# A change to a kernel

A Trainium2 kernel in Tile. Each change is traced through the code before it is run; then its result is given, and at the end why.

## The inputs

From the reference program:

~~~python
D_MODEL = 1024
BATCH = 1
SEQ = 1024
DEPTH = 1
MIX_WIDTH = D_MODEL
GLA_WIDTH = MIX_WIDTH // 2
CONV_WIDTH = MIX_WIDTH - GLA_WIDTH
GLA_HEADS = 4
GLA_DV = GLA_WIDTH // GLA_HEADS
GLA_DK = GLA_DV // 2
GLA_KEY_WIDTH = GLA_HEADS * GLA_DK
GATE_RANK = 16
GATE_TAU = 16.0
CHUNK = 64
CONV_GROUPS = 8
CONV_K = 3
D_FF = 2816
EPS = 1e-6
SPLIT_SIZES = (GLA_KEY_WIDTH,
               GLA_KEY_WIDTH,
               GLA_WIDTH,
               GLA_WIDTH,
               GATE_RANK,
               CONV_WIDTH,
               CONV_WIDTH,
               CONV_WIDTH)
SPLIT_POINTS = tuple(int(v) for v in np.cumsum(SPLIT_SIZES)[:-1])
PROJ_WIDTH = int(sum(SPLIT_SIZES))
kernel_name = "hymba_style_gla_shortconv_macaron"
_drawn_inputs = setup_inputs
def setup_inputs(seed: int = 0) -> dict:
    key = jax.random.key(seed)
    ks = jax.random.split(key, 20)
    f32 = jnp.float32
    def nrm(k, shape, fan_in):
        return jax.random.normal(k, shape, f32) * (fan_in ** -0.5)
    def gain(k, shape):
        return 1.0 + 0.02 * jax.random.normal(k, shape, f32)
    return {
        "x": jax.random.normal(ks[0], (BATCH, SEQ, D_MODEL), f32),
        "ffn1_norm": gain(ks[1], (DEPTH, D_MODEL)),
        "ffn1_w_gate": nrm(ks[2], (DEPTH, D_MODEL, D_FF), D_MODEL),
        "ffn1_w_up": nrm(ks[3], (DEPTH, D_MODEL, D_FF), D_MODEL),
        "ffn1_w_down": nrm(ks[4], (DEPTH, D_FF, D_MODEL), D_FF),
        "mix_norm": gain(ks[5], (DEPTH, D_MODEL)),
        "w_in": nrm(ks[6], (DEPTH, D_MODEL, PROJ_WIDTH), D_MODEL),
        "w_a2": nrm(ks[7], (DEPTH, GATE_RANK, GLA_KEY_WIDTH), GATE_RANK),
        "b_a": 0.01 * jax.random.normal(ks[8], (DEPTH, GLA_KEY_WIDTH), f32),
        "gla_out_norm": gain(ks[9], (DEPTH, GLA_DV)),
        "conv_w": nrm(ks[10], (DEPTH, CONV_K, CONV_WIDTH), CONV_K),
        "w_out": nrm(ks[11], (DEPTH, MIX_WIDTH, D_MODEL), MIX_WIDTH),
        "ffn2_norm": gain(ks[12], (DEPTH, D_MODEL)),
        "ffn2_w_gate": nrm(ks[13], (DEPTH, D_MODEL, D_FF), D_MODEL),
        "ffn2_w_up": nrm(ks[14], (DEPTH, D_MODEL, D_FF), D_MODEL),
        "ffn2_w_down": nrm(ks[15], (DEPTH, D_FF, D_MODEL), D_FF),
        "final_norm": gain(ks[16], (D_MODEL,)),
    }
def setup_inputs(seed=0):
    import zlib
    import numpy as np
    out = dict(_drawn_inputs(seed))
    spreads = {}
    factors = {'ffn1_norm': 4.558,
     'b_a': 23.446,
     'gla_out_norm': 34.388,
     'ffn2_norm': 8.0,
     'final_norm': 8.177}
    for name, (base, spread) in spreads.items():
        noise = np.random.default_rng([zlib.crc32(name.encode()), seed]).standard_normal(out[name].shape)
        drawn = base * np.exp(spread * noise) if base else spread * noise
        out[name] = __import__('jax').numpy.asarray(drawn.astype(out[name].dtype))
    for name, factor in factors.items():
        out[name] = (out[name] * factor).astype(out[name].dtype)
    return out
~~~

## The kernel

This version passes the check below. Lines that stand in the diff are not repeated here, as marked.

~~~python
from contextlib import ExitStack
import numpy as np
import concourse.bass as bass
import concourse.tile as tile
from concourse import mybir
from concourse._compat import with_exitstack
F32 = mybir.dt.float32
F32R = mybir.dt.float32r
I32 = mybir.dt.int32
AF = mybir.ActivationFunctionType
ALU = mybir.AluOpType
P = 128
D = 1024
T = 1024
KT = D // P
NT = T // P
HALF = 512
DFF = 2816
NG = DFF // 256
H = 4
DK = 64
LEVELS = (64, 32, 16, 8, 4, 2, 1)
EPS = 1e-6
TAU = 16.0
GRP = {"q": 0, "k": 1, "g": 2, "u": 4, "b": 6, "c": 8}
@with_exitstack
def trunk(ctx: ExitStack, tc: tile.TileContext, a, out):
    nc = tc.nc
    ctx.enter_context(nc.allow_non_contiguous_dma(reason="small layouts"))
    cp = ctx.enter_context(tc.tile_pool(name="cp", bufs=1))
    xp = ctx.enter_context(tc.tile_pool(name="xp", bufs=1))
    hp = ctx.enter_context(tc.tile_pool(name="hp", bufs=4))
    rp = ctx.enter_context(tc.tile_pool(name="rp", bufs=3))
    wp = ctx.enter_context(tc.tile_pool(name="wp", bufs=8))
    gp = ctx.enter_context(tc.tile_pool(name="gp", bufs=8))
    mp = ctx.enter_context(tc.tile_pool(name="mp", bufs=6))
    sp = ctx.enter_context(tc.tile_pool(name="sp", bufs=2))
    pp = ctx.enter_context(tc.tile_pool(name="pp", bufs=8, space=bass.MemoryType.PSUM))
    uid = [0]
    def nm(s):
        uid[0] += 1
        return f"{s}_{uid[0]}"
    def bank(s):
        return pp.tile([P, 512], F32, tag="ps", name=nm(s))
    def gl(s, dt=F32):
        return gp.tile([P, 1024], dt, tag="g", name=nm(s))
    def md(s, dt=F32):
        return mp.tile([P, 1024], dt, tag="m", name=nm(s))
    xs = []
    for t in range(NT):
        xs.append(xp.tile([P, D], F32, tag=f"x{t}", name=f"x{t}"))
    def load_x(t):
        nc.sync.dma_start(out=xs[t], in_=a["x"][t * P:(t + 1) * P, :])
    def load_gain(name):
        g = md("gain")
        nc.gpsimd.dma_start(out=g, in_=a[name].partition_broadcast(P))
        return g
    ident = cp.tile([P, P], F32, name="ident")
    nc.scalar.dma_start(out=ident, in_=a["ident"])
    nhalf = cp.tile([P, 4], F32, name="nhalf")
    nc.vector.memset(nhalf, -0.5)
    def split(src, hi, lo):
        nc.scalar.copy(hi, src)
        nc.vector.tensor_tensor(lo, src, hi.bitcast(F32), op=ALU.subtract)
    def load_unit(src):
# ... lines 66 to 77 stand in the diff
        r = sp.tile([P, 4], F32, tag="rs", name=nm("rs"))
        nc.gpsimd.tensor_tensor(r[:, :n], ms[:, :n], nhalf[:, :n], op=ALU.pow)
        return r
    def normed(t, gain):
        xn = md("xn")
        ss = sp.tile([P, 4], F32, tag="ss", name=nm("ss"))
        nc.scalar.activation(xn, xs[t], AF.Square, accum_out=ss[:, 0:1])
# ... lines 85 to 94 stand in the diff
            ps = bank("tp")
            for k in range(4):
                kk = 4 * j + k
# ... lines 98 to 112 stand in the diff
        return ps
    def down(t, acts, wds, scale):
        for dh in range(2):
# ... lines 116 to 163 stand in the diff
        ps = bank("alr")
        i = 0
        for k in range(KT):
# ... lines 167 to 311 stand in the diff
            for c in range(2):
                for p in range(2):
# ... lines 314 to 324 stand in the diff
            po = bank("o")
            for p in range(2):
                if not first:
                    o = p * 512 + c * P
                    nc.tensor.matmul(po[:, p * 256:(p + 1) * 256], qi[:, o:o + P], state[:, p, :],
# ... lines 330 to 337 stand in the diff
                for h in range(H):
                    p0, p = DK * (h % 2), h // 2
                    pv = pst[p0:p0 + DK, p * P:(p + 1) * P]
                    nc.tensor.matmul(pv, kt[:, c * 256 + h * DK:c * 256 + (h + 1) * DK],
                                     v[:, h * P:(h + 1) * P], start=True, stop=True)
                for h in range(H):
                    p0, p = DK * (h % 2), h // 2
                    pv = pst[p0:p0 + DK, p * P:(p + 1) * P]
# ... lines 346 to 413 stand in the diff
    nc.vector.memset(ones, 1.0)
    masks = cp.tile([P, len(LEVELS), 64], I32, name="masks")
    nc.scalar.dma_start(out=masks, in_=a["masks"])
    ind = cp.tile([P, 2], F32, name="ind")
    nc.scalar.dma_start(out=ind, in_=a["ind"])
    w_a2 = cp.tile([32, 256], F32, name="w_a2")
    for i in range(2):
        nc.scalar.dma_start(out=w_a2[16 * i:16 * i + 16, :], in_=a["w_a2"])
    b_a = cp.tile([P, 2], F32, name="b_a")
    nc.scalar.dma_start(out=b_a, in_=a["b_a"])
    gon = cp.tile([P, 1], F32, name="gon")
    nc.scalar.dma_start(out=gon, in_=a["gla_out_norm"])
# ... lines 426 to 465 stand in the diff
def _constants():
    j = np.arange(P)[:, None]
    masks = np.zeros((P, len(LEVELS), 64), np.int32)
    for li, s in enumerate(LEVELS):
        i = (np.arange(64) // s) * 2 * s
        masks[:, li, :] = (j >= i[None]) & (j < i[None] + s)
    ind = np.zeros((P, 2), np.float32)
    ind[:DK, 0] = 1
    ind[DK:, 1] = 1
    return {"ident": np.eye(P, dtype=np.float32), "masks": masks, "ind": ind}
def kernel(**inputs):
    import concourse.bacc as bacc
    from concourse.bass_utils import run_bass_kernel_spmd
    i = {k: np.asarray(v) for k, v in inputs.items()}
    w = i["w_in"][0]
    fm = np.concatenate([w[:, 0:512], w[:, 1024:1536], w[:, 1552:3088]], axis=1)
    arr = {
        "x": i["x"].reshape(T, D),
        "ffn1_norm": i["ffn1_norm"].reshape(D),
        "mix_norm": i["mix_norm"].reshape(D),
        "ffn2_norm": i["ffn2_norm"].reshape(D),
        "final_norm": i["final_norm"].reshape(D),
        "ffn1_w_gate": _cut(i["ffn1_w_gate"][0], 4, 256),
        "ffn1_w_up": _cut(i["ffn1_w_up"][0], 4, 256),
        "ffn1_w_down": i["ffn1_w_down"][0],
        "ffn2_w_gate": _cut(i["ffn2_w_gate"][0], 4, 256),
        "ffn2_w_up": _cut(i["ffn2_w_up"][0], 4, 256),
        "ffn2_w_down": i["ffn2_w_down"][0],
        "w_fm": _cut(fm, 4, 256),
        "w_v": _cut(w[:, 512:1024], 2, 512)[0],
        "w_a1": w[:, 1536:1552].reshape(KT, P, 16).transpose(1, 0, 2),
        "w_a2": i["w_a2"][0],
        "b_a": i["b_a"].reshape(2, P).T,
        "gla_out_norm": i["gla_out_norm"].reshape(P, 1),
        "conv_w": i["conv_w"][0].reshape(3, 4, P).transpose(2, 1, 0),
        "w_out": i["w_out"][0],
    }
    arr.update(_constants())
    arr = {k: np.ascontiguousarray(v) for k, v in arr.items()}
    nc = bacc.Bacc("TRN2", target_bir_lowering=False, num_devices=1)
    aps = {k: nc.dram_tensor(f"in_{k}", v.shape, mybir.dt.from_np(v.dtype), kind="ExternalInput").ap()
           for k, v in arr.items()}
    out = nc.dram_tensor("out_0", (T, D), F32, kind="ExternalOutput").ap()
    with tile.TileContext(nc) as tc:
        trunk(tc, aps, out)
    r = run_bass_kernel_spmd(nc, [{f"in_{k}": v for k, v in arr.items()}], core_ids=[0])
    return r.results[0]["out_0"].reshape(i["x"].shape)
~~~

## The check

Each version is built for the chip and then run in the instruction-level simulator with its race detector on. The run must end, and the outputs must be finite and agree with the reference within bounds. A version can fail by a data race, a semaphore race, a deadlock, NaN or inf, wrong values, a read of memory that it has not written, or a refusal by the build. The simulator fills memory that was never written with NaN and refuses most reads of bytes that still belong to an earlier tile. Tile gives a tile its slot at its first write; tiles of one tag take their slots in the order in which the code first writes them, while other ready work may be reordered; a deadlock over slots is found when the kernel is built.

## Change 1, to the kernel above

~~~diff
--- before.py
+++ after.py
@@ -66,12 +66,51 @@
         raw = rp.tile([P, 1024], F32, tag="raw", name=nm("raw"))
         nc.sync.dma_start(out=raw, in_=src)
         return raw
-    def weight(src, pool=None):
-        raw = load_unit(src)
-        mk = pool or (lambda s, dt: wp.tile([P, 1024], dt, tag="w", name=nm(s)))
-        hi, lo = mk("whi", F32R), mk("wlo", F32R)
-        split(raw, hi, lo)
-        return hi, lo
+    todo = list(order(a))
+    ready, used = [], {"w": 0, "g": 0}
+    cap = {"w": 4, "g": 2}
+    wanted = [0]
+    def ahead(n=1):
+        for _ in range(n):
+            if wanted[0] and used["w"] < cap["w"]:
+                wanted[0] -= 1
+                used["w"] += 1
+            if not todo or used[todo[0][0]] >= cap[todo[0][0]]:
+                return
+            tag, src = todo.pop(0)
+            used[tag] += 1
+            raw = load_unit(src)
+            mk = gl if tag == "g" else lambda s, dt: wp.tile([P, 1024], dt, tag="w", name=nm(s))
+            hi, lo = mk("whi", F32R), mk("wlo", F32R)
+            split(raw, hi, lo)
+            ready.append((tag, hi, lo))
+    def take(n):
+        while len(ready) < n:
+            k = len(ready)
+            ahead()
+            assert len(ready) > k
+        us = ready[:n]
+        del ready[:n]
+        return us
+    def retire(us):
+        for u in us:
+            used[u[0]] -= 1
+    clock, later = [0.0], []
+    def spawn(gen, wait=0.0):
+        later.append([clock[0] + wait, gen])
+    def tick(us):
+        ahead()
+        clock[0] += us
+        for e in list(later):
+            if e[0] <= clock[0]:
+                w = next(e[1], None)
+                if w is None:
+                    later.remove(e)
+                else:
+                    e[0] = clock[0] + w
+    def finish():
+        while later:
+            tick(100.0)
     def rstd_of(ss, n, width):
         ms = sp.tile([P, 4], F32, tag="ms", name=nm("ms"))
         nc.vector.tensor_scalar(ms[:, :n], ss[:, :n], 1.0 / width, EPS, op0=ALU.mult, op1=ALU.add)
@@ -85,10 +124,13 @@
         r = rstd_of(ss, 1, D)
         nc.vector.scalar_tensor_tensor(xn, xs[t], r[:, 0:1], gain, op0=ALU.mult, op1=ALU.mult)
         return xn
-    def norm_tile(t, gain, hs):
+    def new_h(hs):
+        hs.append(tuple(hp.tile([P, KT, HALF], F32R, tag="h", name=nm("h")) for _ in range(2)))
+    def norm_tile(t, gain, hs, wait=5.0):
         xn = normed(t, gain)
-        if t % 4 == 0:
-            hs.append(tuple(hp.tile([P, KT, HALF], F32R, tag="h", name=nm("h")) for _ in range(2)))
+        yield wait
+        if len(hs) == t // 4:
+            new_h(hs)
         hi, lo = hs[t // 4]
         c0 = (t % 4) * P
         for j in range(2):
@@ -98,15 +140,14 @@
                 nc.tensor.transpose(ps[:, k * P:(k + 1) * P], xn[:, kk * P:(kk + 1) * P], ident)
             v = ps.rearrange("p (k c) -> p k c", k=4)
             split(v, hi[:, 4 * j:4 * j + 4, c0:c0 + P], lo[:, 4 * j:4 * j + 4, c0:c0 + P])
-    def passes(st, mv):
-        return ((st[0], mv[0]), (st[0], mv[1]), (st[1], mv[0]))
+    PASSES = ((0, 0), (0, 1), (1, 0))
     def proj(units, f, h):
         ps = bank("pj")
         n = 0
         for kh in range(2):
-            w = [u.rearrange("p (k c) -> p k c", k=4) for u in units[kh]]
+            w = [u.rearrange("p (k c) -> p k c", k=4) for u in units[kh][1:]]
             for k in range(4):
-                for i, j in ((0, 0), (0, 1), (1, 0)):
+                for i, j in PASSES:
                     nc.tensor.matmul(ps, w[i][:, k, f * P:(f + 1) * P], h[j][:, 4 * kh + k, :],
                                      start=(n == 0), stop=(n == 23))
                     n += 1
@@ -116,48 +157,54 @@
             ps = bank("dn")
             n, last = 0, 3 * len(acts) - 1
             for (st, wd) in zip(acts, wds):
-                for i, j in ((0, 0), (0, 1), (1, 0)):
-                    nc.tensor.matmul(ps, st[i], wd[j][:, dh * 512:(dh + 1) * 512],
+                for i, j in PASSES:
+                    nc.tensor.matmul(ps, st[i], wd[1 + j][:, dh * 512:(dh + 1) * 512],
                                      start=(n == 0), stop=(n == last))
                     n += 1
             xv = xs[t][:, dh * 512:(dh + 1) * 512]
             nc.vector.scalar_tensor_tensor(xv, ps, scale, xv, op0=ALU.mult, op1=ALU.add)
-    def ffn(wg, wu, wd, hs, after):
-        for g in range(NG):
-            sg, act = {}, {}
-            def gate(n):
-                sg[n] = md("sg")
-                for f in range(2):
-                    ps = proj(ug, f, hs[n])
-                    nc.scalar.activation(sg[n][:, f * 512:(f + 1) * 512], ps, AF.Silu)
-            def up(n):
-                for f in range(2):
-                    ps = proj(uu, f, hs[n])
-                    sv = sg[n][:, f * 512:(f + 1) * 512]
-                    nc.vector.tensor_tensor(sv, ps, sv, op=ALU.mult)
-                act[n] = gl("ahi", F32R), gl("alo", F32R)
-                split(sg[n], *act[n])
-            ug = [weight(wg[g, kh]) for kh in range(2)]
-            if g > 0:
-                gate(0)
-                gate(1)
-            uu = [weight(wu[g, kh]) for kh in range(2)]
-            for n in range(2):
-                if g == 0:
-                    gate(n)
-                up(n)
-            ud = [weight(wd[(2 * g + f) * P:(2 * g + f + 1) * P, :], gl) for f in range(2)]
-            for t in range(NT):
-                n, c = t // 4, (t % 4) * P
-                down(t, [tuple(z[:, f * 512 + c:f * 512 + c + P] for z in act[n]) for f in range(2)], ud, 0.5)
-                if g == NG - 1:
-                    after(t)
-    def group(name, i=0):
-        gi = GRP[name] + i
-        return [weight(a["w_fm"][gi, kh]) for kh in range(2)]
+    def ffn(g, hs, after):
+        sg, act = {}, {}
+        def gate(n):
+            sg[n] = md("sg")
+            for f in range(2):
+                ps = proj(ug, f, hs[n])
+                nc.scalar.activation(sg[n][:, f * 512:(f + 1) * 512], ps, AF.Silu)
+                tick(5.2)
+        def up(n):
+            for f in range(2):
+                ps = proj(uu, f, hs[n])
+                sv = sg[n][:, f * 512:(f + 1) * 512]
+                nc.vector.tensor_tensor(sv, ps, sv, op=ALU.mult)
+                if f == 1:
+                    act[n] = gl("ahi", F32R), gl("alo", F32R)
+                    split(sg[n], *act[n])
+                tick(5.2)
+        ug = take(2)
+        if g > 0:
+            gate(0)
+            gate(1)
+            retire(ug)
+        uu = take(2)
+        for n in range(2):
+            if g == 0:
+                gate(n)
+            up(n)
+        if g == 0:
+            retire(ug)
+        retire(uu)
+        ud = take(2)
+        for t in range(NT):
+            n, c = t // 4, (t % 4) * P
+            down(t, [tuple(z[:, f * 512 + c:f * 512 + c + P] for z in act[n]) for f in range(2)], ud, 0.5)
+            if after is not None:
+                spawn(after(t))
+            tick(2.6)
+        retire(ud)
     def project_decay(h):
-        ra = cp.tile([P, KT, 16], F32, tag="ra", name=nm("ra"))
+        ra = sp.tile([P, KT, 16], F32, tag="cu", name=nm("ra"))
         nc.scalar.dma_start(out=ra, in_=a["w_a1"])
+        assert not wanted[0]
         wa = wp.tile([P, KT, P], F32R, tag="w", name=nm("wa"))
         nc.gpsimd.memset(wa.bitcast(F32), 0.0)
         split(ra, wa[:, :, 0:16], wa[:, :, 16:32])
@@ -167,145 +214,166 @@
             for j in range(2):
                 nc.tensor.matmul(ps, wa[:, k, :], h[j][:, k, :], start=(i == 0), stop=(i == 2 * KT - 1))
                 i += 1
-        al = gl("al")
-        nc.scalar.copy(al[0:32, 0:512], ps[0:32, :])
-        z = gl("z")
+        retire([("w",)])
+        z = gl("b")
+        al = z[0:32, 512:1024]
+        nc.scalar.copy(al, ps[0:32, :])
+        yield z
         for p in range(2):
             pz = bank("z")
-            nc.tensor.matmul(pz, w_a2[:, p * P:(p + 1) * P], al[0:32, 0:512], start=True, stop=True)
+            nc.tensor.matmul(pz, w_a2[:, p * P:(p + 1) * P], al, start=True, stop=True)
             nc.scalar.activation(z[:, p * 512:(p + 1) * 512], pz, AF.Identity, bias=b_a[:, p:p + 1])
         e = gl("e")
         nc.scalar.activation(e, z, AF.Abs)
         nc.scalar.activation(e, e, AF.Exp, scale=-1.0)
         nc.scalar.activation(e, e, AF.Ln, bias=1.0)
-        nc.vector.scalar_tensor_tensor(z, z, 0.0, e, op0=ALU.min, op1=ALU.subtract)
-        b = gl("b")
+        nc.vector.scalar_tensor_tensor(e, z, 0.0, e, op0=ALU.min, op1=ALU.subtract)
         for c in range(8):
             o = slice(c * P, (c + 1) * P)
-            nc.vector.tensor_tensor_scan(b[:, o], ones, z[:, o], 0.0, op0=ALU.mult, op1=ALU.add)
-        return b
+            nc.vector.tensor_tensor_scan(z[:, o], ones, e[:, o], 0.0, op0=ALU.mult, op1=ALU.add)
+        yield z
     def project_fm(name, h):
         dst = gl(name)
-        u = group(name)
+        u = take(2)
         for f in range(2):
             ps = proj(u, f, h)
             if name == "q":
                 nc.scalar.mul(dst[:, f * 512:(f + 1) * 512], ps, DK ** -0.5)
             else:
                 nc.scalar.copy(dst[:, f * 512:(f + 1) * 512], ps)
+            tick(5.2)
+        retire(u)
         return dst
     def project_v(vs, h):
         vs += [md("v") for _ in range(2)]
         pss = [bank("v") for _ in range(4)]
         for kq in range(4):
-            u = weight(a["w_v"][kq])
+            u = take(1)
             for t in range(4):
                 for k in range(2):
                     kk = 2 * kq + k
-                    for i, j in ((0, 0), (0, 1), (1, 0)):
-                        nc.tensor.matmul(pss[t], h[i][:, kk, t * P:(t + 1) * P], u[j][:, k * 512:(k + 1) * 512],
+                    for i, j in PASSES:
+                        nc.tensor.matmul(pss[t], h[i][:, kk, t * P:(t + 1) * P], u[0][1 + j][:, k * 512:(k + 1) * 512],
                                          start=(kk == 0 and i == 0 and j == 0), stop=(kk == KT - 1 and i == 1))
-        for t in range(4):
-            nc.scalar.copy(vs[t // 2][:, (t % 2) * 512:(t % 2 + 1) * 512], pss[t])
+            retire(u)
+            if kq == 3:
+                for t in range(4):
+                    nc.scalar.copy(vs[t // 2][:, (t % 2) * 512:(t % 2 + 1) * 512], pss[t])
+            tick(5.2)
     def project_g(sg, h):
         for i in range(2):
-            u = group("g", i)
+            u = take(2)
             s = md("g")
             for f in range(2):
                 ps = proj(u, f, h)
                 nc.scalar.activation(s[:, f * 512:(f + 1) * 512], ps, AF.Silu)
+                tick(5.2)
+            retire(u)
             sg.append(s)
-            yield
-    def short_conv(zs, h, n):
-        for i in range(2):
-            uc = group("c", i)
-            cu = []
-            for f in range(2):
-                t = sp.tile([P, 514], F32, tag="cu", name=nm("cu"))
-                ps = proj(uc, f, h)
-                nc.scalar.copy(t[:, 2:514], ps)
-                cu.append(t)
-            yield
-            uu = group("u", i)
-            z = md("z")
-            for f in range(2):
-                ft = 2 * i + f
-                ps = proj(uu, f, h)
-                t = cu[f]
-                nc.vector.tensor_tensor(t[:, 2:514], ps, t[:, 2:514], op=ALU.mult)
-                if n == 0:
-                    nc.gpsimd.memset(t[:, 0:2], 0.0)
-                    nc.gpsimd.tensor_copy(carry[:, ft, :], t[:, 512:514])
-                else:
-                    nc.gpsimd.tensor_copy(t[:, 0:2], carry[:, ft, :])
-                zv = z[:, f * 512:(f + 1) * 512]
-                nc.vector.tensor_scalar_mul(zv, t[:, 2:514], conv_w[:, ft, 2:3])
-                for j in (1, 0):
-                    nc.vector.scalar_tensor_tensor(zv, t[:, j:j + 512], conv_w[:, ft, j:j + 1], zv,
-                                                   op0=ALU.mult, op1=ALU.add)
-            yield
-            ub = group("b", i)
-            for f in range(2):
-                ps = proj(ub, f, h)
-                zv = z[:, f * 512:(f + 1) * 512]
-                nc.vector.tensor_tensor(zv, ps, zv, op=ALU.mult)
-            zs.append(z)
-            yield
-    def hsplit(src):
-        hi = hp.tile([P, KT, HALF], F32R, tag="h", name=nm("act"))
-        v = hi.rearrange("p k c -> p (k c)")
-        for i in range(2):
-            split(src[i], v[:, i * 1024:(i + 1) * 1024], v[:, 2048 + i * 1024:2048 + (i + 1) * 1024])
-        return hi
+    def short_conv(z, i, h, n):
+        uc = take(2)
+        cu = []
+        for f in range(2):
+            t = sp.tile([P, 514], F32, tag="cu", name=nm("cu"))
+            ps = proj(uc, f, h)
+            nc.scalar.copy(t[:, 2:514], ps)
+            cu.append(t)
+            tick(5.2)
+        retire(uc)
+        uu = take(2)
+        for f in range(2):
+            ft = 2 * i + f
+            ps = proj(uu, f, h)
+            t = cu[f]
+            nc.vector.tensor_tensor(t[:, 2:514], ps, t[:, 2:514], op=ALU.mult)
+            if n == 0:
+                nc.gpsimd.memset(t[:, 0:2], 0.0)
+                nc.gpsimd.tensor_copy(carry[:, ft, :], t[:, 512:514])
+            else:
+                nc.gpsimd.tensor_copy(t[:, 0:2], carry[:, ft, :])
+            zv = z[:, f * 512:(f + 1) * 512]
+            nc.vector.tensor_scalar_mul(zv, t[:, 2:514], conv_w[:, ft, 2:3])
+            for j in (1, 0):
+                nc.vector.scalar_tensor_tensor(zv, t[:, j:j + 512], conv_w[:, ft, j:j + 1], zv,
+                                               op0=ALU.mult, op1=ALU.add)
+            tick(5.2)
+        retire(uu)
+        ub = take(2)
+        for f in range(2):
+            ps = proj(ub, f, h)
+            zv = z[:, f * 512:(f + 1) * 512]
+            nc.vector.tensor_tensor(zv, ps, zv, op=ALU.mult)
+            tick(5.2)
+        retire(ub)
+    def parts(src, i, hi, lo):
+        split(src[i], hi[i], lo[i])
+    def in_h(name):
+        t = hp.tile([P, 4, 1024], F32R, tag="h", name=nm(name))
+        return [t[:, i, :] for i in range(2)], [t[:, 2 + i, :] for i in range(2)]
     def gla_scores(at, q, k, b):
         at += [gl("at") for _ in range(2)]
         for t in at:
             nc.gpsimd.memset(t, 0.0)
-        for li, s in enumerate(LEVELS):
-            yield
-            nb = 512 // s
-            z = gl("zz")
-            def blk(t):
-                return t.rearrange("p (n s) -> p n s", s=2 * s)
-            zb, bb = blk(z), blk(b)
-            nc.vector.tensor_tensor(zb, bb, bb[:, :, s - 1:s].to_broadcast([P, nb, 2 * s]), op=ALU.subtract)
-            for (lo_, sc, src) in ((0, -1.0, k), (s, 1.0, q)):
-                zv = zb[:, :, lo_:lo_ + s]
-                nc.scalar.activation(zv, zv, AF.Exp, scale=sc / TAU)
-                nc.vector.tensor_tensor(zv, zv, blk(src)[:, :, lo_:lo_ + s], op=ALU.mult)
-            pss = [bank("sc") for _ in range(2)]
-            for m in range(8):
+        zq = gl("zq")
+        nc.gpsimd.memset(zq, 0.0)
+        prev = None
+        for li, s in enumerate(LEVELS + (None,)):
+            if prev is not None:
+                pz, ps_, pli = prev
+                pss = [bank("sc") for _ in range(2)]
+                for m in range(8):
+                    o = (m % 4) * P
+                    nc.tensor.matmul(pss[m // 4][:, o:o + P], pz[:, m * P:(m + 1) * P], zq[:, m * P:(m + 1) * P],
+                                     start=True, stop=True)
+            if s is not None:
+                z = gl("zz")
+                def blk(t):
+                    return t.rearrange("p (n s) -> p n s", s=2 * s)
+                zb, bb = blk(z), blk(b)
+                nc.gpsimd.tensor_tensor(zb, bb, bb[:, :, s - 1:s].to_broadcast([P, 512 // s, 2 * s]),
+                                        op=ALU.subtract)
+                nc.scalar.activation(zb[:, :, 0:s], zb[:, :, 0:s], AF.Exp, scale=-1.0 / TAU)
+                nc.scalar.activation(zb[:, :, s:], zb[:, :, s:], AF.Exp, scale=1.0 / TAU)
+                yield 5.0
+            if prev is not None:
+                for p in range(2):
+                    dst = at[p].rearrange("p (m n s) -> p m n s", m=8, s=2 * ps_)[:, :, :, ps_:]
+                    src = pss[p].rearrange("p (m n s) -> p m n s", m=8, s=ps_)
+                    msk = masks[:, pli:pli + 1, :].to_broadcast([P, 8, 64]).rearrange("p m (n s) -> p m n s", s=ps_)
+                    nc.vector.copy_predicated(dst, msk, src)
+            if s is not None:
+                nc.vector.tensor_tensor(zb[:, :, 0:s], zb[:, :, 0:s], blk(k)[:, :, 0:s], op=ALU.mult)
                 for hh in range(2):
-                    p0, o = DK * hh, (m % 2) * 512 + (m // 2) * P
-                    zc = z[p0:p0 + DK, o:o + P]
-                    rhs = zc.rearrange("p (n s) -> p n s", s=2 * s)[:, :, s:2 * s]
-                    nc.tensor.matmul(pss[hh][:, m * 64:(m + 1) * 64], zc, rhs, start=True, stop=True)
-            for hh in range(2):
-                dst = at[hh].rearrange("p (m n s) -> p m n s", m=8, s=2 * s)[:, :, :, s:2 * s]
-                src = pss[hh].rearrange("p (m n s) -> p m n s", m=8, s=s)
-                msk = masks[:, li:li + 1, :].to_broadcast([P, 8, 64]).rearrange("p m (n s) -> p m n s", s=s)
-                nc.vector.copy_predicated(dst, msk, src)
-    def gla_prepare(q, k, b):
+                    pr = slice(DK * hh, DK * hh + DK)
+                    def second(t):
+                        return t[pr].rearrange("p (m n s) -> p m n s", m=8, s=2 * s)[:, :, :, s:]
+                    dst = zq[pr].rearrange("p (m h n s) -> p m h n s", m=8, h=2, s=s)[:, :, hh]
+                    nc.vector.tensor_tensor(dst, second(z), second(q), op=ALU.mult)
+                prev = (z, s, li)
+                yield 5.0
+    def gla_prepare(r, q, k, b):
+        bc = b.rearrange("p (n s) -> p n s", s=P)
+        dec = sp.tile([P, 8], F32, tag="dec", name=nm("dec"))
+        nc.scalar.activation(dec, bc[:, :, P - 1:P].rearrange("p n s -> p (n s)"), AF.Exp, scale=1.0 / TAU)
+        kd = gl("kd")
+        kc = kd.rearrange("p (n s) -> p n s", s=P)
+        nc.gpsimd.tensor_tensor(kc, bc, bc[:, :, P - 1:P].to_broadcast([P, 8, P]), op=ALU.subtract)
         qk = gl("qk")
         nc.vector.tensor_tensor(qk, q, k, op=ALU.mult)
+        qi = b
+        nc.scalar.activation(qi, b, AF.Exp, scale=1.0 / TAU)
+        yield 5.0
         pd = bank("dg")
         for c in range(4):
             for p in range(2):
                 o = p * 512 + c * P
                 nc.tensor.matmul(pd[:, c * H + 2 * p:c * H + 2 * p + 2], qk[:, o:o + P], ind, start=True, stop=True)
+        nc.scalar.activation(kd, kd, AF.Exp, scale=-1.0 / TAU)
+        nc.vector.tensor_tensor(qi, qi, q, op=ALU.mult)
+        nc.vector.tensor_tensor(kd, kd, k, op=ALU.mult)
         dg = sp.tile([P, 16], F32, tag="dg", name=nm("dg"))
         nc.vector.tensor_copy(dg, pd[:, 0:16])
-        bc = b.rearrange("p (n s) -> p n s", s=P)
-        dec = sp.tile([P, 8], F32, tag="dec", name=nm("dec"))
-        nc.scalar.activation(dec, bc[:, :, P - 1:P].rearrange("p n s -> p (n s)"), AF.Exp, scale=1.0 / TAU)
-        qi = gl("qi")
-        nc.scalar.activation(qi, b, AF.Exp, scale=1.0 / TAU)
-        nc.vector.tensor_tensor(qi, qi, q, op=ALU.mult)
-        kd = gl("kd")
-        kc = kd.rearrange("p (n s) -> p n s", s=P)
-        nc.vector.tensor_tensor(kc, bc, bc[:, :, P - 1:P].to_broadcast([P, 8, P]), op=ALU.subtract)
-        nc.scalar.activation(kd, kd, AF.Exp, scale=-1.0 / TAU)
-        nc.vector.tensor_tensor(kd, kd, k, op=ALU.mult)
+        yield 5.0
         kt = gl("kt")
         for cc in range(2):
             ps = bank("kt")
@@ -314,11 +382,11 @@
                     o = p * 512 + (2 * cc + c) * P
                     nc.tensor.transpose(ps[:, (2 * c + p) * P:(2 * c + p + 1) * P], kd[:, o:o + P], ident)
             nc.scalar.copy(kt[:, cc * 512:(cc + 1) * 512], ps)
-        return dg, dec, qi, kt
+        r += [dg, dec, qi, kt]
+        yield 5.0
     def gla_chunks(os_, n, at, prep, vs):
         dg, dec, qi, kt = prep
         for c in range(4):
-            yield
             v = vs[c // 2][:, (c % 2) * 512:(c % 2 + 1) * 512]
             first = n == 0 and c == 0
             last = n == 1 and c == 3
@@ -330,8 +398,8 @@
                                      start=True, stop=False)
                 for hh in range(2):
                     h = 2 * p + hh
-                    j = (2 * c + p) * P
-                    nc.tensor.matmul(po[:, h * P:(h + 1) * P], at[hh][:, j:j + P], v[:, h * P:(h + 1) * P],
+                    j = (2 * c + hh) * P
+                    nc.tensor.matmul(po[:, h * P:(h + 1) * P], at[p][:, j:j + P], v[:, h * P:(h + 1) * P],
                                      start=first, stop=first or hh == 1)
             if not last:
                 pst = bank("st")
@@ -346,68 +414,97 @@
                     sv = state[p0:p0 + DK, p, (h % 2) * P:(h % 2 + 1) * P]
                     nc.vector.scalar_tensor_tensor(sv, sv, dec[p0:p0 + DK, p * 4 + c:p * 4 + c + 1], pv,
                                                    op0=ALU.mult, op1=ALU.add)
-            ot = gl("o")
-            o = ot[:, 0:512]
+            if c % 2 == 0:
+                os_.append(gl("o"))
+            o = os_[c // 2][:, (c % 2) * 512:(c % 2 + 1) * 512]
             ss = sp.tile([P, 4], F32, tag="ss", name=nm("ss"))
             for h in range(H):
                 hs_ = slice(h * P, (h + 1) * P)
                 nc.vector.scalar_tensor_tensor(o[:, hs_], v[:, hs_], dg[:, c * H + h:c * H + h + 1], po[:, hs_],
                                                op0=ALU.mult, op1=ALU.add)
-                nc.scalar.activation(ot[:, 512 + h * P:512 + (h + 1) * P], o[:, hs_], AF.Square,
-                                     accum_out=ss[:, h:h + 1])
+                nc.scalar.activation(po[:, hs_], o[:, hs_], AF.Square, accum_out=ss[:, h:h + 1])
             r = rstd_of(ss, 4, P)
             ov = o.rearrange("p (h d) -> p h d", h=H)
             nc.vector.tensor_tensor(ov, ov, r.unsqueeze(2).to_broadcast([P, H, P]), op=ALU.mult)
-            os_.append(o)
-    def gla_gate(os_, sg):
-        for c in range(4):
-            pt = bank("ot")
-            for h in range(H):
-                nc.tensor.transpose(pt[:, h * P:(h + 1) * P], os_[c][:, h * P:(h + 1) * P], ident)
-            for i in range(2):
-                sv = sg[i].rearrange("p (h c) -> p h c", h=2)[:, :, c * P:(c + 1) * P]
-                nc.vector.scalar_tensor_tensor(sv, pt[:, i * 256:(i + 1) * 256].rearrange("p (h c) -> p h c", h=2),
-                                               gon[:, 0:1], sv, op0=ALU.mult, op1=ALU.mult)
-        return sg
-    def out_proj(n, part, act):
-        av = act.rearrange("p k c -> p (k c)")
+            yield 5.0
+    def gla_gate(os_, sg, c):
+        pt = bank("ot")
+        for h in range(H):
+            o = (c % 2) * 512 + h * P
+            nc.tensor.transpose(pt[:, h * P:(h + 1) * P], os_[c // 2][:, o:o + P], ident)
         for i in range(2):
-            wo = [weight(a["w_out"][(4 * part + 2 * i + f) * P:(4 * part + 2 * i + f + 1) * P, :]) for f in range(2)]
+            sv = sg[i].rearrange("p (h c) -> p h c", h=2)[:, :, c * P:(c + 1) * P]
+            nc.vector.scalar_tensor_tensor(sv, pt[:, i * 256:(i + 1) * 256].rearrange("p (h c) -> p h c", h=2),
+                                           gon[:, 0:1], sv, op0=ALU.mult, op1=ALU.mult)
+    def out_proj(n, part, act, after=None):
+        for i in range(2):
+            wo = take(2)
             for t in range(4):
                 acts = []
                 for f in range(2):
-                    o = (2 * i + f) * 512 + t * P
-                    acts.append((av[:, o:o + P], av[:, 2048 + o:2048 + o + P]))
+                    o = f * 512 + t * P
+                    acts.append((act[0][i][:, o:o + P], act[1][i][:, o:o + P]))
                 down(4 * n + t, acts, wo, 1.0)
-            yield
-    def mix(n, h):
-        b = project_decay(h)
-        k, q = project_fm("k", h), project_fm("q", h)
-        at, vs, zs, sg, os_ = [], [], [], [], []
-        def attention():
-            yield from gla_scores(at, q, k, b)
-            yield
-            prep = gla_prepare(q, k, b)
-            yield from gla_chunks(os_, n, at, prep, vs)
-        def projections():
-            project_v(vs, h)
-            yield
-            yield from short_conv(zs, h, n)
-            yield from project_g(sg, h)
-        att, pro = attention(), projections()
-        for _ in pro:
-            next(att, None)
-            next(att, None)
-        return att, zs, sg, os_
+                if after is not None and i == 1:
+                    spawn(after(4 * n + t))
+                tick(2.6)
+            retire(wo)
+    def attention(n, r):
+        yield 0.0
+        yield from gla_scores(r["at"], r["q"], r["k"], r["b"])
+        yield from gla_prepare(r["prep"], r["q"], r["k"], r["b"])
+        yield from gla_chunks(r["o"], n, r["at"], r["prep"], r["v"])
+        while len(r["g"]) < 2:
+            yield 0.0
+        for c in range(4):
+            gla_gate(r["o"], r["g"], c)
+            if c % 2:
+                yield 2.6
+        hi, lo = r["room"]()
+        for i in range(2):
+            parts(r["g"], i, hi, lo)
+            if i == 0:
+                yield 2.6
+        r["act"] = hi, lo
+    def conv_parts(r):
+        yield 5.0
+        hi, lo = in_h("z")
+        for i in range(2):
+            parts(r["z"], i, hi, lo)
+            if i == 0:
+                yield 5.0
+        r["zact"] = hi, lo
+    def mix(n, h, front):
+        r = {x: [] for x in ("at", "prep", "v", "z", "g", "o")}
+        def conv(i):
+            r["z"].append(md("z"))
+            short_conv(r["z"][i], i, h, n)
+        if front:
+            wanted[0] = 1
+            conv(0)
+        dec = project_decay(h)
+        next(dec)
+        r["k"] = project_fm("k", h)
+        r["b"] = next(dec)
+        r["q"] = project_fm("q", h)
+        spawn(attention(n, r))
+        project_v(r["v"], h)
+        if not front:
+            conv(0)
+        conv(1)
+        project_g(r["g"], h)
+        return r
     for t in range(4):
         load_x(t)
     gain = load_gain("ffn1_norm")
     hs = []
     for t in range(4):
-        norm_tile(t, gain, hs)
+        spawn(norm_tile(t, gain, hs))
+    finish()
     for t in range(4, NT):
         load_x(t)
-        norm_tile(t, gain, hs)
+        spawn(norm_tile(t, gain, hs))
+    finish()
     state = cp.tile([P, 2, 256], F32, name="state")
     nc.vector.memset(state, 0.0)
     ones = cp.tile([P, P], F32, name="ones")
@@ -426,40 +523,69 @@
     conv_w = cp.tile([P, 4, 3], F32, name="conv_w")
     nc.scalar.dma_start(out=conv_w, in_=a["conv_w"])
     carry = cp.tile([P, 4, 2], F32, name="carry")
-    hm, box = [], {}
-    def after1(t):
+    hm, hf, box = [], [], {}
+    def to_mix(t):
         if t == 0:
             box["gain"] = load_gain("mix_norm")
-        norm_tile(t, box["gain"], hm)
-    ffn(a["ffn1_w_gate"], a["ffn1_w_up"], a["ffn1_w_down"], hs, after1)
-    att, zs, sg, os_ = mix(0, hm[0])
-    for _ in att:
-        pass
-    z0 = hsplit(zs)
-    o0 = hsplit(gla_gate(os_, sg))
-    att, zs, sg, os_ = mix(1, hm[1])
-    z1 = hsplit(zs)
-    for part, act in ((1, z0), (0, o0)):
-        for _ in out_proj(0, part, act):
-            next(att, None)
-    for _ in att:
-        pass
-    gain = load_gain("ffn2_norm")
-    hf = []
-    o1 = hsplit(gla_gate(os_, sg))
+        yield from norm_tile(t, box["gain"], hm)
+    for g in range(NG):
+        if g == NG - 1:
+            wanted[0] = 1
+        ffn(g, hs, to_mix if g == NG - 1 else None)
+    m0 = mix(0, hm[0], False)
+    m0["room"] = lambda: in_h("o")
+    spawn(conv_parts(m0))
+    m1 = mix(1, hm[1], True)
+    m1["room"] = lambda: ([gl("o", F32R) for _ in range(2)], [gl("o", F32R) for _ in range(2)])
+    spawn(conv_parts(m1))
+    out_proj(0, 1, m0["zact"])
+    out_proj(0, 0, m0["act"])
+    def to_ffn2(t):
+        if t == 0:
+            box["gain"] = load_gain("ffn2_norm")
+        yield from norm_tile(t, box["gain"], hf)
     for t in range(4):
-        norm_tile(t, gain, hf)
-    for part, act in ((1, z1), (0, o1)):
-        for _ in out_proj(1, part, act):
-            pass
-    for t in range(4, NT):
-        norm_tile(t, gain, hf)
-    def after2(t):
+        spawn(to_ffn2(t), 5.0 * t)
+    out_proj(1, 1, m1["zact"])
+    assert "act" in m1
+    out_proj(1, 0, m1["act"], to_ffn2)
+    def last(t):
         if t == 0:
             box["gain"] = load_gain("final_norm")
+        yield 0.0
         y = normed(t, box["gain"])
         nc.sync.dma_start(out=out[t * P:(t + 1) * P, :], in_=y)
-    ffn(a["ffn2_w_gate"], a["ffn2_w_up"], a["ffn2_w_down"], hf, after2)
+    for g in range(NG):
+        ffn(g, hf, last if g == NG - 1 else None)
+    finish()
+def order(a):
+    def ffn(i):
+        for g in range(NG):
+            yield from (("w", a[f"ffn{i}_w_{w}"][g, kh]) for w in ("gate", "up") for kh in range(2))
+            yield from (("g", a[f"ffn{i}_w_down"][(2 * g + f) * P:(2 * g + f + 1) * P, :]) for f in range(2))
+    def group(name, i=0):
+        return (("w", a["w_fm"][GRP[name] + i, kh]) for kh in range(2))
+    def conv(i):
+        for name in "cub":
+            yield from group(name, i)
+    def out():
+        for kt in (4, 5, 6, 7, 0, 1, 2, 3):
+            yield "w", a["w_out"][kt * P:(kt + 1) * P, :]
+    yield from ffn(1)
+    for n in range(2):
+        if n == 1:
+            yield from conv(0)
+        yield from group("k")
+        yield from group("q")
+        yield from (("w", a["w_v"][kq]) for kq in range(4))
+        if n == 0:
+            yield from conv(0)
+        yield from conv(1)
+        yield from group("g", 0)
+        yield from group("g", 1)
+    yield from out()
+    yield from out()
+    yield from ffn(2)
 def _cut(w, kper, cols):
     n = w.shape[1] // cols
     return w.reshape(KT // kper, kper, P, n, cols).transpose(3, 0, 2, 1, 4).reshape(n, KT // kper, P, kper * cols)
~~~

### Trace

1. Hunks in order.
 - `weight` becomes a queue: `order(a)`, `ahead`, `take`, `retire`, plus a clock (`spawn`, `tick`, `finish`). It touches tags raw, w (8 slots) and g (8).
 - `norm_tile` becomes a generator, and `new_h` is added (h, 4 slots).
 - `proj` and `down` index `[1:]` and `1 + j`. `ffn` handles one g per call.
 - `project_decay` moves `ra` to tag cu, places `al` inside `z`, and scans into `z`.
 - The conv, v and g projections gain ticks.
 - `gla_scores` gets `zq`, with `at` indexed by pair. `gla_prepare` puts `qi` over `b`.
 - `gla_chunks` packs two chunks per o tile and squares into `po`.
 - `out_proj`, `mix`, the drivers and `order` are new.

2. Unit order. Does each `take` get its own weights? `order` for n=0 gives k, q, v×4, conv0 (c,u,b), conv1, g0, g1. `mix(0, ..., False)` takes k, q, v, conv(0), conv(1), g. For n=1 conv0 comes first, and `if front: conv(0)` matches. The out list 4,5,6,7,0..3 matches part 1, then part 0. A unit is `(tag, hi, lo)`, so `units[kh][1:]` and `wd[1 + j]` select hi/lo correctly.

3. Tag w. Cap 4 units is 8 tiles, exactly the slots.
 - The two `finish()` calls give 2 + 2 ticks, so 4 units are ready.
 - In ffn g=10 the first gate ticks find used w = 4, so `wanted` stays and the down units load into g.
 - After `retire(ug)` used is 2. The next tick reserves (3) and loads k0 (4). After `retire(uu)` k1 and q0 load.
 - At `wa`: six weight tiles plus one is 7, and `assert not wanted[0]` holds.
 - In mix 1, c is already ready. The first tick reserves and loads u0; after `retire(uc)` used is 2 and u1 loads.
 - The same repeats for b and k0, so `assert len(ready) > k` is met. Each `retire` follows the unit's last matmul.

4. Tag g in an ffn: two down units are 4 tiles and `act` adds 4, total 8. The next down units load only after `retire(ud)`, when the old acts have no later reader. That is full but not over.

5. Attention timing, n=0. After `spawn` there are 4 + 6 + 6 + 4 = 20 ticks of 5.2.
 - Tick 1 is the `yield 0.0`. Scores take ticks 2–15, prepare 16–18, c=0 at 19, c=1 at 20.
 - In mix 1's conv(0), c=2 and c=3 run at 21 and 22, gates at 23 and 24, `parts` at 25 and 26. Conv(0) has exactly six ticks, so attention 0 ends before mix 1 writes its `b`.
 - g live in scores: b, k, q, at×2, zq, zz = 7. The previous zz is last read by the matmuls issued ahead of the new zz.
 - Prepare: b, k, q, at×2, kd, qk = 7. Chunks: qi, at×2, kt, o×2 = 6.

6. Attention n=1. The 14 ticks inside mix 1 reach score step 14. Output ticks are 2.6, so a 5.0 wait costs two.
 - The last score is at tick 2, prepare 4/6/8, chunks 10/12/14/16, gates 18 and 19 (clock + 2.6 is the same sum on both sides), parts 20 and 21.
 - `out_proj(1, 1, ...)` ends at tick 24, so `assert "act" in m1` holds. The four room tiles coexist with at most the two o tiles. ffn2's down units come only after all four gate/up units, hence after the last `wo` is retired.

7. Tag h. `hm` takes 4 when ffn1's `hs` has no more readers. In mix 1: `hm[1]`×2, z0, o0 = 4. The `room` call cannot come before project_g's second append, so `hm[0]` is dead. z1 is written after mix 1 returns. Then z1 + `hf[0]`×2 = 3, and `hf[1]` comes after out_proj(1,1). No overflow.

8. Tag m, 6 slots.
 - Initial finish: gain + 4 xn = 5.
 - Mix 0: v×2, z×2, g×2 = 6, after xn6 and xn7 end at k's first tick.
 - Mix 1's z is first written after tick 22, when v is dead and z0 split; g×2, z1 and the new z are 4.
 - At out_proj(1,1): g×2, gain, at most two xn.

9. Are activations complete before projections? `hm[0]` tiles end at down ticks 2..5 counting from zero. `hf[1]`'s t=7 ends inside gate(0) of ffn2, and gate(1) at g=0 follows up(0). `box["gain"]` is loaded by t=0, which is first in `later`.

10. Decay. `al = z[0:32, 512:1024]` is read by both matmuls. The p=0 activation writes columns 0:512; the p=1 one writes over `al` only after reading `pz`, so the second matmul has finished. The scan reads `e` and writes `z`. `ra` needs 512 B of a 2080 B cu slot, and both older cu tiles are finished in mix 1.

11. Score layout. z column is p·512 + c·128, so m = 4p + c. `zq` rows of head hh are filled only at half hh of each 128 columns; the rest stays zero from the memset. Output column c·128 + hh·64 + i matches `at[p]` block 2c+hh, and the reader uses `j = (2 * c + hh) * P` with `at[p]`.
 For s=64 n is 1; s=8 gives [64,8,8,8]; s=1 gives [64,8,64,1]; both sides agree. Second-half key columns now hold a plain exp, but the mask keeps only first-half j. Both exponents are non-positive, so values multiplied by zero are finite. `zq` is rewritten after the previous level's matmuls in code, a WAR the framework tracks.

12. Prepare: `dec` and `kc` read `b` before the in-place Exp makes it `qi`; no later user wants b. kd's exponent is non-positive.

13. Operands. GpSimd subtractions use SBUF only. `nc.scalar.activation(po[:, hs_], ...)` writes fp32 to PSUM, which the Trainium skill's PSUM page permits. VectorE reads the next head from the same bank; that page makes simultaneous access an error, but both go through tile `po` and get ordered by bank. Head h's columns are consumed before being overwritten.

14. PSUM slots: project_v holds 4 banks over three ticks. Score matmuls start at tick 4, after the v copies, so `sc` adds 2 only then. Between kq trips attention allocates none. The peak is below 8. `carry` for ft 0,1 is written in mix 0 before mix 1 reads it.

15. Weighing: no fault was found. The riskiest new access is the `al` overlay with the reuse of full tags w, g and m. It is closed by the `pz` dependence and by attention 0 ending within conv(0)'s six ticks. Remaining doubt lies in slot pressure and lines left out. The forecast is a pass.

Verdict before the run: it passes the check (chance of passing: 88 in 100).

### Result

The version passed the check.

## Why change 1 passed

A near version deadlocked:

~~~text
DeadlockException: Deadlock detected!
Tile wa_644_4684 (needed by I-4685, InstMemset from kernel.py::204) is waiting for a slot of tag 'w' of pool 'wp' (bufs=8); all of that tag's slots are held by whi_560_4292, whi_566_4328, whi_575_4406, whi_585_4438, wlo_561_4293, wlo_567_4329, wlo_576_4407, wlo_586_4439.
Tile raw_675_4932 (needed by I-4933, InstDMACopy from kernel.py::67) is waiting for a slot of tag 'raw' of pool 'rp' (bufs=3); all of that tag's slots are held by raw_659_4834, raw_663_4866, raw_672_4902.
If the tiles on a line above must be live at the same time, raise bufs= for their tag or give some of them another tag.
  line 626, in kernel: with tile.TileContext(nc) as tc:
~~~

From that version to this one:

~~~diff
--- before.py
+++ after.py
@@ -70,6 +70,10 @@
     ready, used = [], {"w": 0, "g": 0}
     cap = {"w": 4, "g": 2}
+    wanted = [0]
     def ahead(n=1):
         for _ in range(n):
+            if wanted[0] and used["w"] < cap["w"]:
+                wanted[0] -= 1
+                used["w"] += 1
             if not todo or used[todo[0][0]] >= cap[todo[0][0]]:
                 return
@@ -201,4 +205,5 @@
         ra = sp.tile([P, KT, 16], F32, tag="cu", name=nm("ra"))
         nc.scalar.dma_start(out=ra, in_=a["w_a1"])
+        assert not wanted[0]
         wa = wp.tile([P, KT, P], F32R, tag="w", name=nm("wa"))
         nc.gpsimd.memset(wa.bitcast(F32), 0.0)
@@ -210,4 +215,5 @@
                 nc.tensor.matmul(ps, wa[:, k, :], h[j][:, k, :], start=(i == 0), stop=(i == 2 * KT - 1))
                 i += 1
+        retire([("w",)])
         z = gl("b")
         al = z[0:32, 512:1024]
@@ -475,4 +481,5 @@
             short_conv(r["z"][i], i, h, n)
         if front:
+            wanted[0] = 1
             conv(0)
         dec = project_decay(h)
@@ -523,4 +530,6 @@
         yield from norm_tile(t, box["gain"], hm)
     for g in range(NG):
+        if g == NG - 1:
+            wanted[0] = 1
         ffn(g, hs, to_mix if g == NG - 1 else None)
     m0 = mix(0, hm[0], False)
~~~

The easiest place to break is `wa` in mix 0, which takes a `w` slot outside the unit queue. `cap = {"w": 4, "g": 2}` lets four units, or eight tiles, fill all eight slots.

In the near version, recounting `order` and the ticks, the last ffn1 group prefetches k0, k1, q0 and q1. The message fits: `wa` waits while four `whi` and four `wlo` tiles hold every slot. Those holders are likely these units. Their matmuls write `pj` banks, whose tag `ps` is first written in code order. The `alr` bank comes before them and is written only by matmuls that read `wa`, so the slots cannot free first. The raw tile line is likely a consequence: later splits need `w` slots queued behind `wa`.

Here `wanted[0] = 1` is set before the last ffn group. After `retire(ug)`, `ahead` turns it into `used["w"] += 1`, so only k0, k1 and q0 load: six tiles, with `wa` as the seventh. `assert not wanted[0]` checks that the reservation was made, and `retire([("w",)])` returns it after the `wa` matmuls are written.

In mix 1, the count without the reservation leaves only k0 and k1 unretired at `wa`, so the near failure belongs likely to mix 0 (mix 1 alone: not run).

The deciding rule, eight slots and first writes in code order, comes from the code, the stated check and the message.

The trace in hindsight. Step 3 decided it: six weight tiles plus `wa` is seven of eight.

Step 6 is false at "reach score step 14". The first of the 14 ticks in mix 1 is spent on `yield 0.0`, so they reach step 13. Step 14 runs at output tick 2, as that step's own later line has it, and its remaining tick numbers hold.

Step 9 is loose at "first in `later`". When `to_ffn2(0)` is spawned, attention 1 still stands ahead of it; it is only the first of the generators that use the gain, which is enough.

Step 15 ranked the `al` overlay and the full tags as riskiest without naming the reservation, though step 3 had closed it.

The pass settles the doubt on slot pressure at the build, and those on left-out lines and the order around `po` for the simulator only. Step 13's bank ordering also leaned on the framework; nothing here was run on a chip.

To carry over. When a prefetch queue may fill every slot of a tag, count the tiles that are taken from that tag outside the queue, and check that one is reserved before units used only afterwards can load.
